# A change to a kernel

A Trainium2 kernel in Tile. Each change is traced through the code before it is run; then its result is given, and at the end why.

## The inputs

From the reference program:

~~~python
D_MODEL = 2048
BATCH = 1
SEQ = 256
DEPTH = 2
CHUNK = 64
Q_BLOCK = 128
N_A = DEPTH // 2
N_B = DEPTH - N_A
RWKV_HEAD = 64
RWKV_HEADS = D_MODEL // RWKV_HEAD
DECAY_LORA = max(32, int(round(1.8 * D_MODEL ** 0.5 / 32)) * 32)
AAA_LORA = max(32, int(round(1.8 * D_MODEL ** 0.5 / 32)) * 32)
GN_EPS = 64e-5
DIFF_HEADS = D_MODEL // 256
DIFF_HEAD_DIM = D_MODEL // DIFF_HEADS // 2
SUBLN_EPS = 1e-5
DEEPNORM_ALPHA = (2.0 * DEPTH) ** 0.25
DEEPNORM_BETA = (8.0 * DEPTH) ** -0.25
LN_EPS = 1e-5
DEPTH_2 = 1
NSA_HEADS = 8
NSA_KV_GROUPS = 2
NSA_HG = NSA_HEADS // NSA_KV_GROUPS
NSA_DK = 128
NSA_WIDTH = NSA_HEADS * NSA_DK
KV_W = NSA_KV_GROUPS * NSA_DK
CMP_BLOCK = 32
CMP_STRIDE = 16
SEL_BLOCK = 64
SEL_TOPN = 16
WINDOW = 512
FORCE = 1e4
NEG = -1e30
RET_HEADS = 4
RET_DK = 256
RET_DV = 256
RET_WIDTH = RET_HEADS * RET_DV
RET_CHUNK = 128
ROPE_BASE = 10000.0
GN_EPS_2 = 1e-6
MIX_WIDTH = NSA_WIDTH + RET_WIDTH
T5_BUCKETS = 32
T5_MAX_DIST = 128
D_FF = 4 * D_MODEL
def setup_inputs(seed=0):
    out = dict(first_inputs(seed))
    for name, value in second_inputs(seed + 1).items():
        if name != "x":
            out[name + "_2"] = value
    return out
def setup_inputs(seed=0):
    import zlib
    import numpy as np
    out = dict(_drawn_inputs(seed))
    spreads = {}
    factors = {'a_mu_lora': 3.639,
     'a_w1': 8.0,
     'a_w2': 8.0,
     'a_k_k': 5.708,
     'a_k_a': 3.93,
     'a_gn_g': 4.117,
     'a_gn_b': 8.0,
     'b_lambda': 8.0,
     'b_subln_g': 5.415,
     'cmp_pe_k_2': 8.0,
     'cmp_b1_k_2': 51.568,
     'cmp_b1_v_2': 8.0}
    for name, (base, spread) in spreads.items():
        noise = np.random.default_rng([zlib.crc32(name.encode()), seed]).standard_normal(out[name].shape)
        drawn = base * np.exp(spread * noise) if base else spread * noise
        out[name] = __import__('jax').numpy.asarray(drawn.astype(out[name].dtype))
    for name, factor in factors.items():
        out[name] = (out[name] * factor).astype(out[name].dtype)
    return out
~~~

## The kernel

This version passes the check below. Parts that the changes do not touch are left out, as marked.

~~~python
import math
from contextlib import ExitStack
import numpy as np
import concourse.bass as bass
import concourse.tile as tile
from concourse import mybir
F32 = mybir.dt.float32
FR = mybir.dt.float32r
AF = mybir.ActivationFunctionType
OP = mybir.AluOpType
AX = mybir.AxisListType.X
PS = bass.MemoryType.PSUM
DRAM = bass.MemoryType.DRAM
D = 2048
T = 256
KT = 16
ALPHA = 4.0 ** 0.25
LN_EPS = 1e-5
GN_EPS = 64e-5
# ... lines 20 to 28 stand in the diff
    c = {}
    p = np.arange(128)
    c["ident"] = np.eye(128, dtype=np.float32)
    same = (p[:, None] // 64) == (p[None, :] // 64)
    incl = same & (p[:, None] <= p[None, :])
# ... lines 34 to 40 stand in the diff
    c["id16"] = np.broadcast_to(np.eye(16, dtype=np.float32).reshape(1, 256), (128, 256))
    k = np.arange(256)
    dist = []
    for tt, hi in ((0, 128), (1, 256)):
        q = tt * 128 + p
        d = np.abs(q[:, None] - k[None, :hi]).astype(np.float64)
        dist.append(np.where(k[None, :hi] // 64 <= q[:, None] // 64, d, 1e32))
    c["dist"] = np.concatenate(dist, 1).astype(np.float32)
    inv = 10000.0 ** (-np.arange(0, 256, 2, dtype=np.float64) / 256)
    inv = inv.astype(np.float32).astype(np.float64)
    ang = (np.arange(256, dtype=np.float64)[:, None] * inv[None, :]).astype(np.float32).astype(np.float64)
    c["cos"] = np.cos(ang).reshape(2, 128, 128).transpose(1, 0, 2).reshape(128, 256).astype(np.float32)
    c["sin"] = np.sin(ang).reshape(2, 128, 128).transpose(1, 0, 2).reshape(128, 256).astype(np.float32)
    dec_r = []
    for h in range(4):
        lg = math.log(1.0 - 2.0 ** (-5.0 - h))
        m, q = p[:, None].astype(np.float64), np.arange(256)[None, :]
        full = np.where(q >= m, np.exp(np.maximum(q - m, 0) * lg), 0.0) / 16.0
        dec_r.append(np.concatenate([full, full[:, :128]], 1))
    c["ret"] = np.concatenate(dec_r, 1).astype(np.float32)
    c["v31"] = (p >= 31).astype(np.float32)[:, None]
    off, parts = {}, []
    n = 0
    for name, a in c.items():
        off[name] = (n, a.shape[1])
        parts.append(a)
        n += a.shape[1]
    pack = np.ascontiguousarray(np.concatenate(parts, 1), dtype=np.float32)
    rel = 255 - np.arange(384)
    nn = np.maximum(rel, 0)
    nf = np.maximum(nn, 1).astype(np.float32)
    large = 16 + (np.log(nf / np.float32(16)) / np.float32(np.log(128 / 16)) * np.float32(16)).astype(np.int32)
    large = np.minimum(large, 31)
    bucket = np.where(nn < 16, nn, large)
    onehot = np.zeros((33, 384), np.float32)
# ... lines 76 to 78 left out
    return pack, off, onehot
_PACK, _OFF, _ONEHOT = const_tables()
def body(tc, I, out, dbg=None, stop=99):
    nc = tc.nc
    V, S, G, PE = nc.vector, nc.scalar, nc.gpsimd, nc.tensor
    dbg = dbg or {}
    with ExitStack() as ctx:
        cst = ctx.enter_context(tc.tile_pool(name="cst", bufs=1))
        wr = ctx.enter_context(tc.tile_pool(name="wr", bufs=4))
        hl = ctx.enter_context(tc.tile_pool(name="hl", bufs=4))
        xp = ctx.enter_context(tc.tile_pool(name="xp", bufs=1))
        res = ctx.enter_context(tc.tile_pool(name="res", bufs=1))
        sm = ctx.enter_context(tc.tile_pool(name="sm", bufs=2))
        pa = ctx.enter_context(tc.tile_pool(name="pa", bufs=4, space=PS))
        pm = ctx.enter_context(tc.tile_pool(name="pm", bufs=4, space=PS))
        dr = ctx.enter_context(tc.tile_pool(name="dr", bufs=2, space=DRAM))
        def mbank(*dims):
            t = pm.tile([128, 512], F32, tag="m", name="m")
            if dims:
                n = int(np.prod(dims))
                names = "abcd"[:len(dims)]
                return t[:, :n].rearrange(
                    f"p ({' '.join(names)}) -> p {' '.join(names)}", **{k: v for k, v in zip(names, dims)})
            return t
# ... lines 103 to 105 left out
        def const(name, pool=cst, eng=None):
            o, n = _OFF[name]
            t = pool.tile([128, n], F32, tag="c_" + name, name="c_" + name)
            (eng or S).dma_start(t, I["consts"][:, o:o + n])
            return t
        def load(pool, name, src, shape, eng=None, **kw):
            t = pool.tile(shape, F32, tag=name, name=name, **kw)
            (eng or S).dma_start(t, src)
            return t
        def bc_rows(src, n):
            return bass.AP(tensor=src.tensor, offset=src.offset, ap=[[0, 128], [1, n]])
# ... lines 117 to 121 left out
        S.copy(warm, mhalf)
        lnc = cst.tile([128, 15, KT], F32, name="lnc")
        def rpow(dst, src, n):
            G.tensor_tensor(dst, src, mhalf.to_broadcast([128, n]), op=OP.pow)
        def transpose(dst, src, n=128):
            PE.transpose(dst, src, ident[:n, :n])
# ... lines 128 to 134 left out
        def split_from(hlx, g, ks, ts, src):
            h, l = hlx.h[g][:, ks, ts], hlx.l[g][:, ks, ts]
            S.copy(h, src)
            V.tensor_sub(l, src, h.bitcast(F32))
        def tok_to_hl(hlx, g, src, tts=(0, 1)):
            if hlx.h[g] is None:
                hlx.alloc(g)
            for tt in tts:
                p = mbank(4, 128)
                for i in range(4):
                    transpose(p[:, i], src[:, tt, 128 * i:128 * i + 128])
                split_from(hlx, g, slice(0, 4), slice(128 * tt, 128 * tt + 128), p)
# ... lines 147 to 156 left out
        def in_turn(gens):
            live, waiting = [], list(gens)
            while live or waiting:
                if waiting:
                    live.append(waiting.pop(0))
                live = [g for g in live if next(g, "end") is None]
                if live or waiting:
                    yield
# ... lines 165 to 167 left out
        def dense(hlx, w, n=512, ks=None, hook=None):
            acc = [pa.tile([128, 512], F32, tag="acc", name="acc") for _ in range(2)]
            ks = ks or list(range(KT))
            for q in range(0, len(ks), 2):
# ... lines 172 to 174 left out
                for i in range(2):
                    wh = hl.tile([128, 512], FR, tag="wh", name="wh")[:, :n]
                    wl = hl.tile([128, 512], FR, tag="wl", name="wl")[:, :n]
                    S.copy(wh, r[:, i])
                    V.tensor_sub(wl, r[:, i], wh.bitcast(F32))
                    k = ks[q + i]
                    g, kk = divmod(k, 4)
                    first, last = q + i == 0, q + i == len(ks) - 1
                    for tt in range(2):
                        sl = slice(128 * tt, 128 * tt + 128)
                        a, b = hlx.h[g][:, kk, sl], hlx.l[g][:, kk, sl]
                        o = acc[tt][:, :n]
                        PE.matmul(o, a, wh, start=first, stop=False)
                        PE.matmul(o, a, wl, start=False, stop=False)
                        PE.matmul(o, b, wh, start=False, stop=last)
# ... lines 190 to 193 left out
        def norm_between(hlo, w, evac, finish, hlx, src, gain, offset, w_next, wp):
            def tr(g, tt):
                def go(acc):
                    if hlx.h[g] is None:
                        hlx.alloc(g)
                    p = mbank(4, 128)
# ... lines 200 to 202 left out
                    for i in range(4):
                        c = slice(4 * g + i, 4 * g + i + 1)
                        if offset is None:
                            S.activation(y[:, i], p[:, i], AF.Copy, scale=gain[:, c])
                        else:
                            S.activation(y[:, i], p[:, i], AF.Identity, scale=gain[:, c], bias=offset[:, c])
                    split_from(hlx, g, slice(0, 4), slice(128 * tt, 128 * tt + 128), y)
# ... lines 210 to 224 left out
        def residual_ln(res_block, dst):
            stats = sm.tile([128, 2, 4, 6], F32, tag="st", name="st", bufs=1)
# ... lines 227 to 240 left out
        def gain_rows(dst, gain, offset, after=None):
            for j in range(4):
                for tt in range(2):
                    def piece(j=j, tt=tt):
                        d = dst[:, tt, 512 * j:512 * j + 512]
                        E = (G, V)[j % 2]
                        E.tensor_mul(d, d, gain[j])
                        E.tensor_add(d, d, offset[j])
                        if after:
                            after(tt, j)
                    side.append(piece)
# ... lines 252 to 261 left out
        def lag_block(hlx, w, store, hooks, place=0):
            lag = min(LAG, len(store) + 2)
            acc = [pa.tile([128, 512], F32, tag="acc", name="acc") for _ in range(2)]
            parts = {}
            def products(tt, k):
                g, kk = divmod(k, 4)
                sl = slice(128 * tt, 128 * tt + 128)
                a, b = hlx.h[g][:, kk, sl], hlx.l[g][:, kk, sl]
                wh, wl = parts[k]
                PE.matmul(acc[tt], a, wh, start=k == 0, stop=False)
                PE.matmul(acc[tt], a, wl, start=False, stop=False)
                PE.matmul(acc[tt], b, wh, start=False, stop=k == KT - 1)
            for step in range(KT + lag):
# ... lines 275 to 277 left out
                if step < KT:
# ... lines 279 to 286 left out
                        wh = hl.tile([128, 512], FR, tag="wh", name="wh")
                        wl = hl.tile([128, 512], FR, tag="wl", name="wl")
                    S.copy(wh, raw[:, step % 2])
                    V.tensor_sub(wl, raw[:, step % 2], wh.bitcast(F32))
                    parts[step] = wh, wl
                    products(0, step)
                if step >= lag:
                    products(1, step - lag)
# ... lines 295 to 301 left out
        with ExitStack() as actx:
            ap1 = actx.enter_context(tc.tile_pool(name="ap1", bufs=1))
            ap2 = actx.enter_context(tc.tile_pool(name="ap2", bufs=2))
# ... lines 305 to 307 left out
            for g in range(4):
                if g % 2 == 0:
                    x2g = ap1.tile([128, 2, 4, T], F32, tag=f"AT{g // 2}", name="xg")
                xg.append(x2g[:, g % 2])
# ... lines 312 to 318 left out
            for g in range(4):
                xx = ap2.tile([128, 4, T], F32, tag=("ZR", "KBt")[g // 2], name="xxg", bufs=(3, 2)[g // 2])
                xxg.append(xx)
                E = G if g else V
                for i in range(0, 4, 2):
                    E.tensor_sub(xx[:, i:i + 2, 1:], xg[g][:, i:i + 2, :T - 1], xg[g][:, i:i + 2, 1:])
                    E.tensor_scalar(xx[:, i:i + 2, 0:1], xg[g][:, i:i + 2, 0:1], -1.0, None, op0=OP.mult)
            turns = [0]
            def mix_place():
                turns[0] += 1
                tag = ("ms", "M", "Y", "sig", "Ei")[turns[0] % 5]
                return ap1.tile([128, 2, T], F32, tag=tag, name="ms")
            def mix(dst, x, xx, which, k):
                V.scalar_tensor_tensor(dst, xx, muP[:, which, k:k + 1], x, op0=OP.mult, op1=OP.add)
            def mix_pair(which, q):
                ms = mix_place()
                g, h = divmod(q, 2)
# ... lines 336 to 338 left out
            def mixed(which, ahead=8):
                hx = HL()
                def pair(q):
                    if q % 2 == 0:
                        hx.alloc(q // 2)
                    split_from(hx, q // 2, slice(2 * (q % 2), 2 * (q % 2) + 2), slice(0, T), mix_pair(which, q))
                left = list(range(ahead, 8))
# ... lines 346 to 353 left out
            def mixed_again(which):
                hx = HL()
                for q in range(8):
                    xt = ap2.tile([128, 2, T], F32, tag="k0", name="xt")
                    S.dma_start(xt, I["xT"][:, 2 * q:2 * q + 2])
                    xx = ap1.tile([128, 2, T], F32, tag="xx", name="xx")
# ... lines 360 to 363 left out
                    ms = ap1.tile([128, 2, T], F32, tag="ms", name="ms")
                    for i in range(2):
                        mix(ms[:, i], xt[:, i], xx[:, i], which, 2 * q + i)
                    split_from(hx, q // 2, slice(2 * (q % 2), 2 * (q % 2) + 2), slice(0, T), ms)
# ... lines 368 to 370 left out
            def r_block(j, hook=None):
                acc = dense(hx, I["w_r"][j], hook=hook)
                rT = ap1.tile([128, 4, T], F32, tag="E", name="rT")
                def turn(tt, e):
                    p = mbank(4, 128)
# ... lines 376 to 381 left out
                for tt in range(2):
                    e = ap2.tile([128, 512], F32, tag="k0", name="ev")
                    S.copy(e, acc[tt])
                    soon.append(lambda tt=tt, e=e: turn(tt, e))
            hw = ap1.tile([97, T], F32, name="hw")
            ha = ap1.tile([96, T], F32, name="ha")
            V.memset(hw[96:97], 1.0)
            pt = [mbank(256), mbank(256)]
            def low_rank(q, li):
                w1 = ap1.tile([128, 2, 128], F32, tag="pr", name="lw1")
                S.dma_start(w1, I[("w1", "a1")[li]][:, 2 * q:2 * q + 2])
                wp = ap1.tile([128, 2, 2, 128], FR, tag=("f", "tha")[li], name="lwp")
                S.copy(wp[:, 0], w1)
                V.tensor_sub(wp[:, 1], w1, wp[:, 0].bitcast(F32))
                ms = mix_pair(4 + li, q)
                mh = ap2.tile([128, 2, T], FR, tag="k1", name="mh")
                ml = ap2.tile([128, 2, T], FR, tag="yb", name="ml")
                S.copy(mh, ms)
                V.tensor_sub(ml, ms, mh.bitcast(F32))
                for i in range(2):
                    for n, (a, b) in enumerate(((0, mh), (0, ml), (1, mh))):
                        PE.matmul(pt[li], wp[:, a, i], b[:, i], start=q + i + n == 0, stop=q == 7 and i + n == 3)
            def low_rank_end():
                S.activation(hw[:96], pt[0][:96], AF.Tanh)
                S.copy(ha, pt[1][:96])
# ... lines 407 to 409 left out
            for q in range(8):
                for li in range(2):
                    side.append(lambda q=q, li=li: low_rank(q, li))
                    side.append(lambda: None)
            side.append(low_rank_end)
            for j in range(1, 4):
                r_block(j)
            a0h = ap1.tile([128, KT], F32, name="a0h")
            kah = ap1.tile([128, KT], F32, name="kah")
            kab = ap1.tile([128, KT], F32, name="kab")
# ... lines 420 to 422 left out
            rkm = ap1.tile([128, KT + 24, 2], F32, name="rkm")[:, :KT]
# ... lines 424 to 426 left out
            hx, _ = mixed(1)
            def k_block(j):
                acc = dense(hx, I["w_k"][j])
                kkb = ap1.tile([128, 512], F32, tag="xx", name="kkb")
                S.dma_start(kkb, bc_rows(I["k_k"][512 * j:512 * j + 512], 512))
                kT = ap1.tile([128, 4, T], F32, tag="E", name="kT")
                kkT = ap1.tile([128, 4, T], F32, tag="KB", name="kkT")
                def turn(tt, w, src, dst, cp):
                    p = mbank(4, 128)
# ... lines 436 to 441 left out
                for tt in range(2):
                    k0 = ap2.tile([128, 8, 64], F32, tag="k0", name="k0")
                    k1 = ap2.tile([128, 512], F32, tag="k1", name="k1")
                    k0f = k0.rearrange("p a n -> p (a n)")
                    V.tensor_mul(k0f, acc[tt], kkb)
                    S.copy(k1, acc[tt])
                    sq = ap1.tile([128, 8, 64], F32, tag="sq8", name="sq8")
                    S.activation(sq, k0, AF.Square)
                    ss = sm.tile([128, 8], F32, tag="ss", name="ss")
                    V.reduce_sum(ss, sq, axis=AX)
                    V.tensor_scalar(ss, ss, 1e-24, None, op0=OP.max)
                    rpow(ss, ss, 8)
                    G.tensor_mul(k0, k0, ss[:, :, None].to_broadcast([128, 8, 64]))
                    soon.append(lambda tt=tt, k1=k1: turn(tt, 1, k1, kT, S.copy))
                    later.append(lambda tt=tt, k0f=k0f: turn(tt, 2, k0f, kkT, V.tensor_copy))
                soon.extend(later)
            for j in range(4):
                k_block(j)
            hx, _ = mixed(2)
            vs = []
            def v_block(j, hook):
                acc = dense(hx, I["w_v"][j], hook=hook)
# ... lines 464 to 471 stand in the diff
            S.dma_start(trif, I["consts"][:, _OFF["tri"][0]:_OFF["mask_a"][0]])
            S.copy(tri, trif)
            d2s = [da.tile([2, 16, 4160], F32, name=f"d2_{i}") for i in range(2)]
            zt = ap1.tile([128, 1040], F32, tag="AT0", name="zt")
# ... lines 476 to 481 stand in the diff
                cols = slice(256 * gi, 256 * gi + 256)
                rkl = load(ap2, "rkl", rkd[gi // 2][:, :, u], [128, 3, 2, T], S)
                rj, kg, kkg = rkl[:, 0], rkl[:, 1], rkl[:, 2]
                w2 = load(ap2, "w2", I["w2"][:, :, cols], [97, 2, 256], S)
                zp = mbank(2, 256)
                for tt in range(2):
                    PE.matmul(zp[:, tt], hw[:, 128 * tt:128 * tt + 128], w2[:, 0], start=True, stop=True)
                sl = ap1.tile([128, 2, 256], FR, tag="tha", name="sl")
                sig = ap1.tile([128, 2, 256], F32, name="sig")
                S.activation(sig, zp, AF.Tanh, scale=0.5)
                V.tensor_scalar(sig, sig, 0.5, 0.5, op0=OP.mult, op1=OP.add)
                sh = ap1.tile([128, 2, 256], FR, tag="f", name="sh")
                S.copy(sh, sig)
                V.tensor_sub(sl, sig, sh.bitcast(F32))
                yield 0.9
                E = ap1.tile([128, 2, 2, 2, 128], F32, tag="E", name="E")
                Ei = ap1.tile([128, 2, 2, 128], F32, tag="Ei", name="Ei")
                dec = math.exp(-0.5)
                for ct in range(2):
                    ep = mbank(2, 2, 128)
                    for tt in range(2):
                        for i, part in enumerate((sh, sl)):
                            PE.matmul(ep[:, tt], part[:, tt, 128 * ct:128 * ct + 128], tri, start=i == 0, stop=i == 1)
                    S.activation(E[:, ct], ep, AF.Exp, scale=-dec)
                    S.activation(Ei[:, ct], ep[:, :, 0], AF.Exp, scale=dec)
                PC = sm.tile([128, 2, 4], F32, tag="PC", name="PC", bufs=4)
                V.tensor_copy(PC.rearrange("p c (t e) -> p c t e", t=2), E[:, :, :, 0, 63::64])
                yield 0.9
                zp = mbank(2, 256)
                tha = ap1.tile([128, 2, 256], F32, tag="tha", name="tha")
                f = ap1.tile([128, 2, 256], F32, tag="f", name="f")
                for ct in range(2):
                    PE.matmul(zp[:, ct], w2[:96, 1, 128 * ct:128 * ct + 128], ha, start=True, stop=True)
                for ct in range(2):
                    c = c0 + ct
                    S.activation(tha[:, ct], zp[:, ct], AF.Tanh, bias=a0h[:, c:c + 1], scale=0.5)
                    V.tensor_scalar(f[:, ct], tha[:, ct], kah[:, c:c + 1], kab[:, c:c + 1],
                                    op0=OP.mult, op1=OP.add)
                yield 0.9
                KB = ap1.tile([128, 2, 2, 4, 64], F32, tag="KB", name="KB")
                ZR = ap2.tile([128, 2, 2, 4, 64], F32, tag="ZR", name="ZR", bufs=3)
                q4 = lambda t: t.rearrange("p c t (e n) -> p (c t) e n", e=2)
                KBs = KB.rearrange("p c t s n -> p (c t) s n")
                ZRs = ZR.rearrange("p c t s n -> p (c t) s n")
                c4 = lambda t: t.rearrange("p c (t e n) -> p (c t) e n", t=2, e=2)
                kp = f
                V.tensor_mul(kp, kg, f)
                V.tensor_mul(KBs[:, :, 0::3], c4(kp), q4(Ei))
                ba = tha
                V.scalar_tensor_tensor(ba, tha, 1.0, kkg, op0=OP.add, op1=OP.mult)
# ... lines 532 to 552 stand in the diff
                        PE.matmul(bp[:, tt, 2 * ct:2 * ct + 2], rj[:, ct, 128 * tt:128 * tt + 128],
                                  rkm[:, 2 * gi + ct], start=True, stop=True)
                bon = sm.tile([128, 2, 4], F32, tag="bon", name="bon", bufs=4)
                V.tensor_copy(bon, bp)
                d1 = dr.tile([16, 4160], F32, tag="d1", name="d1")
                ATe = AT.rearrange("p a (t e) n -> p (a t) e n", e=2)
# ... lines 559 to 565 stand in the diff
                blk = [[1040, 64], [64, 16], [1, 16]]
                nc.sync.dma_start(A16, bass.AP(tensor=d1.tensor, offset=d1.offset, ap=blk))
                G.tensor_copy(X16[:, 0].rearrange("p a b -> p (a b)"), id16)
                for s in range(15):
                    n, w = 15 - s, s + 1
                    G.tensor_mul(pr[:, :n, :w], A16[:, s, s + 1:, None].to_broadcast([64, n, w]),
                                 X16[:, 0, s:s + 1, :w].to_broadcast([64, n, w]))
                    G.tensor_add(X16[:, 0, s + 1:, :w], X16[:, 0, s + 1:, :w], pr[:, :n, :w])
                G.tensor_copy(X16[:, 1], X16[:, 0].rearrange("p a b -> p b a"))
                d2 = d2s[gi % 2]
                for v in range(2):
                    G.dma_start(bass.AP(tensor=d2.tensor, offset=d2.offset + v * 66560, ap=blk), X16[:, v])
                W["p", gi] = dict(KB=KB, ZR=ZR, AT=AT, ATe=ATe, PC=PC, bon=bon, d2=d2)
                yield 0.1
            def wkv_products(gi, W, KB, ZR, AT, ATe, PC, bon, d2):
                KBt = ap2.tile([128, 2, 4, 128], F32, tag="KBt", name="KBt")
                for ct in range(2):
                    p = mbank(4, 128)
                    for i in range(4):
# ... lines 585 to 590 stand in the diff
                    nc.sync.dma_start(xd[B].rearrange("p v m t -> p (v m) t"),
                                bass.AP(tensor=d2.tensor, offset=d2.offset + 4160 * eo,
                                        ap=[[64, 64], [8320, 16], [1, 64]]))
                if gi == 0:
# ... lines 595 to 656 stand in the diff
                        for ct in range(2):
                            PE.matmul(sp[:, ct], KBt[:, ct, ci], VU[:, tt, eo, 2 * ct:2 * ct + 2],
                                      start=True, stop=True)
                        Sn = ap2.tile([128, 2, 128], F32, tag="St", name="St")
                        src = sp
                        if ci:
                            V.tensor_add(Sn, sp, St)
                            src = Sn
# ... lines 665 to 689 stand in the diff
                V.tensor_add(y8, y8, st[:, 0, :, None].to_broadcast([128, 8, 64]))
                V.tensor_scalar(st[:, 1], st[:, 1], 1.0 / 64, GN_EPS, op0=OP.mult, op1=OP.add)
                rpow(st[:, 1], st[:, 1], 8)
                E.tensor_mul(y8, y8, st[:, 1, :, None].to_broadcast([128, 8, 64]))
                gn = ap2.tile([128, 2, 256], F32, tag="k1", name="gn")
                G.dma_start(gn, bass.AP(tensor=I["gn"].tensor, offset=I["gn"].offset + 256 * gi,
                                        ap=[[0, 128], [D, 2], [1, 256]]))
                y2 = yb.rearrange("p t a n -> p t (a n)")
                E.tensor_mul(y2, y2, gn[:, 0:1].to_broadcast([128, 2, 256]))
                E.tensor_add(y2, y2, gn[:, 1:2].to_broadcast([128, 2, 256]))
                for tt in range(2):
                    V.tensor_mul(vg[:, tt], vg[:, tt], bon[:, tt, :, None].to_broadcast([128, 4, 64]))
                E.tensor_add(vo[:, :, cols], vo[:, :, cols], y2)
                yield 0.1
            def g_block(j, hook=None, before=None):
                acc = dense(hx, I["w_g"][j], hook=hook)
                before()
                for tt in range(2):
                    th = ap2.tile([128, 512], F32, tag="k0", name="th")
                    S.activation(th, acc[tt], AF.Tanh, scale=0.5)
                    V.scalar_tensor_tensor(th, th, 1.0, acc[tt], op0=OP.add, op1=OP.mult)
                    o = vo[:, tt, 512 * j:512 * j + 512]
                    V.scalar_tensor_tensor(o, o, 0.5, th, op0=OP.mult, op1=OP.mult)
            W = {}
            def begin(gi):
                return wkv_prepare(gi, W)
            def products(gi):
                yield from wkv_products(gi, W, **W.pop(("p", gi)))
            def run(gi):
                while len(vs) <= gi // 2:
                    yield None
                yield from wkv_run(gi, W, **W.pop(gi))
            def finish(gi):
                yield from wkv_finish(gi, **W.pop(("f", gi)))
                W["done"] = gi
# ... lines 725 to 730 stand in the diff
                    m = min(live, key=lambda x: (x[0], x[1]))
                    try:
                        w = next(m[2])
                        m[0] += (w or 0) / m[3]
                        yield w
                    except StopIteration:
                        live.remove(m)
# ... lines 738 to 751 stand in the diff
                yield from finish(7)
            steps = program()
            state = dict(spent=0.0, given=0.0)
            def step():
                try:
                    w = next(steps)
                    state["spent"] = max(state["spent"], state["given"]) if w is None else state["spent"] + w
                    return True
                except StopIteration:
                    return False
            def hook():
                state["given"] += PLAN / (8 * KT)
                while state["spent"] < state["given"] and step():
                    pass
            for j in range(4):
                v_block(j, hook)
            hx = mixed_again(3)
            def done_to(gi):
                while W.get("done", -1) < gi:
# ... lines 771 to 782 left out
        with tc.tile_pool(name="lna", bufs=2) as wp:
            def res_a(tt, j):
                xr = load(wp, "xr", I["x"][128 * tt:128 * tt + 128, 512 * j:512 * j + 512], [128, 512], G, bufs=4)
# ... lines 786 to 791 left out
        def silu_gate(o, acc, wp, scale=None, half=0.5):
            th = wp.tile([128, 512], F32, tag="th", name="th")
            S.activation(th, acc, AF.Tanh, scale=half)
            if scale is not None:
                z = wp.tile([128, 512], F32, tag="gz", name="gz")
                S.activation(z, acc, AF.Copy, scale=scale)
# ... lines 798 to 800 left out
        def block_T(dst, acc, wp, scale=None):
            def turn(tt, e):
                p = mbank(4, 128)
# ... lines 804 to 806 left out
            for tt in range(2):
                e = wp.tile([128, 512], F32, tag="ev", name="ev")
                if scale is None:
                    S.copy(e, acc[tt])
                else:
                    S.activation(e, acc[tt], AF.Copy, scale=scale[:, tt:tt + 1])
                soon.append(lambda tt=tt, e=e: turn(tt, e))
        x2 = x1
        hx2 = HL()
        yp_ = ctx.enter_context(tc.tile_pool(name="yp", bufs=1))
        with ExitStack() as bctx:
# ... lines 818 to 820 left out
            lamp = load(b1, "lamp", bc_rows(I["lam"], 512), [128, 512], G)
# ... lines 822 to 824 left out
            V.reduce_sum(lm[:, 0:2], lv[:, :, 0], axis=AX)
# ... lines 826 to 829 left out
            sub = load(b1, "sub", bc_rows(I["subln"], 256), [128, 256], G)
# ... lines 831 to 839 left out
            for j in range(4):
                acc = dense(hx1, I["w_vb"][j])
                for tt in range(2):
                    S.copy(vt[:, tt, 512 * j:512 * j + 512], acc[tt])
# ... lines 844 to 846 left out
            def diff_head(h, qT):
# ... lines 848 to 851 left out
                for tt in range(2):
                    nk = 128 * (tt + 1)
                    p = mbank(2, nk)
                    for m in range(2):
                        PE.matmul(p[:, m], qT[:, 2 * (h % 2) + m, 128 * tt:128 * tt + 128], kT[:, 2 * h + m, :nk],
                                  start=True, stop=True)
                    sb = b2.tile([128, 2, 256], F32, tag="sb", name="sb", bufs=4)[:, :, :nk]
                    V.scalar_tensor_tensor(sb, p, scale,
                                           bias[:, None, 128 * tt:128 * tt + nk].to_broadcast([128, 2, nk]),
# ... lines 861 to 863 left out
                    V.reduce_max(mx[:, 0:2], sb, axis=AX)
                    V.tensor_scalar(mx[:, 0:2], mx[:, 0:2], -1.0, None, op0=OP.mult)
                    for m in range(2):
                        S.activation(sb[:, m], sb[:, m], AF.Exp, bias=mx[:, m:m + 1], accum_out=sums[:, m:m + 1])
# ... lines 868 to 871 left out
                    sbs.append(sb)
                yield
                yield
                for tt in range(2):
                    pT = mbank(2, 128)
# ... lines 877 to 880 left out
                    aTs.append(aT)
                yield
                for tt in range(2):
                    o = mbank(256)
                    for k in range(tt + 1):
                        PE.matmul(o, aTs[tt][:, k], vt[:, k, 256 * h:256 * h + 256], start=k == 0, stop=k == tt)
                    oe = b2.tile([128, 256], F32, tag="oe", name="oe")
                    junk = b2.tile([128, 256], F32, tag="junk", name="junk")
                    S.copy(oe, o)
                    S.activation(junk, o, AF.Square, accum_out=ss[:, tt:tt + 1])
                    ops.append(oe)
# ... lines 892 to 896 left out
            for j in range(4):
# ... lines 898 to 900 left out
                for h in (2 * j, 2 * j + 1):
                    heads.append(diff_head(h, qT))
                side.append(stepped(in_turn(heads)))
            hob = HL()
            for j in range(4):
# ... lines 906 to 910 left out
                soon.append(lambda j=j: tok_to_hl(hob, j, ob[:, :, 512 * j:512 * j + 512]))
# ... lines 912 to 914 left out
        def rms_stats(parts, n=2):
            r = sm.tile([128, n], F32, tag=f"rms{n}", name="rms")
            V.reduce_sum(r, parts, axis=AX)
# ... lines 918 to 920 left out
        def square_part(src, tt, j, parts, wp):
            junk = wp.tile([128, 512], F32, tag="ev", name="jk")
            S.activation(junk, src[:, tt, 512 * j:512 * j + 512], AF.Square, accum_out=parts[:, tt, j:j + 1])
        ssC = cst.tile([128, 3, 2, 4], F32, name="ssC")
        with tc.tile_pool(name="lnb", bufs=2) as wp:
# ... lines 926 to 934 left out
        with ExitStack() as cctx:
# ... lines 936 to 945 left out
            oneh = load(c1, "oneh", I["onehot"], [33, 384], G)
# ... lines 947 to 950 left out
            def t5_table():
                p = mbank(384)
                PE.matmul(p[:8], t5t, oneh, start=True, stop=True)
                V.tensor_copy(t5s, p[:8])
                G.dma_start(t5d, t5s)
                G.dma_start(t5r, bass.AP(tensor=t5d.tensor, offset=t5d.offset, ap=[[0, 128], [384, 8], [1, 384]]))
                G.dma_start(T5, bass.AP(tensor=t5r.tensor, offset=t5r.offset + 127,
                                        ap=[[8 * 384 - 1, 128], [384, 8], [1, 256]]))
            G.dma_start(v31, I["consts"][:, _OFF["v31"][0]:_OFF["v31"][0] + 1])
# ... lines 960 to 963 left out
            cw2 = load(c1, "cw2", I["cmp_w2"], [128, 2, 128], G)
# ... lines 965 to 983 left out
            def compress(kv):
                hp = mbank(2, 15)
                def fetch(i):
                    nc.sync.dma_start(cw1[:, i % 2], I["cmp_w1"][kv, :, 4 * i:4 * i + 4])
                def piece(i):
                    if i == 0:
                        for ver in range(2):
                            V.tensor_add(cAB[:, ver].rearrange("p g (n l) -> p g n l", l=16),
                                         cT[:, 2 * kv:2 * kv + 2].rearrange("p g (n l) -> p g n l", l=16),
                                         peT[:, kv, None, None, 16 * ver:16 * ver + 16].to_broadcast([128, 2, 16, 16]))
# ... lines 994 to 997 left out
                    for l in range(4 * i, 4 * i + 4):
                        ver, lo = divmod(l, 16)
                        src = cAB[:, ver].rearrange("p g (n l) -> p g n l", l=16)
                        PE.matmul(hp, cw1[:, i % 2, l % 4], src[:, :, ver:ver + 15, lo], start=l == 0, stop=l == 31)
# ... lines 1002 to 1012 left out
                def finish():
                    if kv == 0:
                        p = mbank(2, 15)
                        PE.matmul(p, cw2[:, 0], z[:, 2], start=True, stop=True)
                        V.tensor_copy(kcT[:, :, :15], p)
                    else:
                        p = mbank(2, 128)
                        for g in range(2):
                            PE.matmul(p[:15, g], z[:, 2, g], cw2[:, 1], start=True, stop=True)
# ... lines 1022 to 1025 left out
            def gate_products():
                whl = c1.tile([128, 2 * KT, 2, 32], FR, tag="rt0", name="whl")[:, :KT]
                S.copy(whl[:, :, 0], wg)
                V.tensor_sub(whl[:, :, 1], wg, whl[:, :, 0].bitcast(F32))
                p = mbank(256)
                for k in range(KT):
                    g, kk = divmod(k, 4)
                    PE.matmul(p[:64], whl[:, k], hx2.h[g][:, kk], start=k == 0, stop=k == KT - 1,
                              skip_group_check=True)
                    PE.matmul(p[:32], whl[:, k, 0], hx2.l[g][:, kk], start=False, stop=k == KT - 1,
                              skip_group_check=True)
                S.copy(gT, p[:64])
            def gate_finish():
                for tt in range(2):
                    p = mbank(64)
# ... lines 1041 to 1049 left out
            for i in range(2):
                acc = dense(hx2, I["w_in0"][3 + i])
                for tt in range(2):
                    e = c2.tile([128, 512], F32, tag="ev", name="ev")
                    S.activation(e[:, :256], acc[tt][:, :256], AF.Copy, scale=rs2[:, tt:tt + 1])
                    S.activation(vcat[:, i, tt], acc[tt][:, 256:], AF.Copy, scale=rs2[:, tt:tt + 1])
                    def turn_k(i=i, tt=tt, e=e):
                        p = mbank(2, 128)
# ... lines 1058 to 1060 left out
                    soon.append(turn_k)
# ... lines 1062 to 1143 left out
            def ret_head(h):
# ... lines 1145 to 1158 left out
                st = sm.tile([128, 2, 6], F32, tag="rst", name="rst")
# ... lines 1160 to 1195 left out
        with tc.tile_pool(name="d1", bufs=1) as d1, tc.tile_pool(name="d2", bufs=2) as d2:
# ... lines 1197 to 1216 left out
        with ExitStack() as mctx:
# ... lines 1218 to 1221 left out
            def up(qd):
# ... lines 1223 to 1323 left out
~~~

## The check

Each version is built for the chip and then run in the instruction-level simulator with its race detector on. The run must end, and the outputs must be finite and agree with the reference within bounds. A version can fail by a data race, a semaphore race, a deadlock, NaN or inf, wrong values, a read of memory that it has not written, or a refusal by the build. The simulator fills memory that was never written with NaN and refuses most reads of bytes that still belong to an earlier tile. Tile gives a tile its slot at its first write; tiles of one tag take their slots in the order in which the code first writes them, while other ready work may be reordered; a deadlock over slots is found when the kernel is built.

## Change 1, to the kernel above

~~~diff
--- before.py
+++ after.py
@@ -20,9 +20,9 @@
 RMS_EPS = 1e-6
 LAM_INIT = 0.8 - 0.6 * math.exp(-0.3)
 MASKED = -1e30
-PLAN = 203.0
-SP = ((0.0, 0.2), (0.2, 0.8), (0.6, 0.8))
-PAUSE = 8.0
+PLAN = 230.0
+SP = ((0.5, 0.7), (0.2, 0.8), (0.6, 0.8))
+SLOW = 4.0
 AHEAD = 2
 LAG = 10
 def const_tables():
@@ -34,7 +34,7 @@
     excl = same & (p[:, None] < p[None, :])
     c["tri"] = np.concatenate([incl, excl], 1).astype(np.float32)
     s, t = p[:, None] % 64, np.arange(64)[None, :]
-    c["mask_a"] = np.concatenate([s < t, s <= t], 1).astype(np.float32)
+    c["mask_a"] = np.concatenate([s <= t, s < t, s <= t], 1).astype(np.float32)
     r = p[:, None] % 64
     c["off"] = (r // 16 > t // 16).astype(np.float32)
     c["bdiag"] = same.astype(np.float32)
@@ -464,8 +464,10 @@
                 for tt in range(2):
                     S.copy(vo[:, tt, 512 * j:512 * j + 512], acc[tt])
                 vs.append(j)
-            tables = load(ap1, "tables", I["consts"][:, _OFF["mask_a"][0]:_OFF["id16"][0]], [128, 320])
-            mask_a, off, bdiag = tables[:, 0:128], tables[:, 128:192], tables[:, 192:320]
+            tables = load(ap1, "tables", I["consts"][:, _OFF["mask_a"][0]:_OFF["id16"][0]], [128, 384])
+            off, bdiag = tables[:, 192:256], tables[:, 256:384]
+            mask_a = bass.AP(tensor=tables.tensor, offset=tables.offset,
+                             ap=[list(tables.ap[0]), [0, 2], [64, 2], [1, 128]])
             id16 = load(ap1, "id16", I["consts"][0:64, _OFF["id16"][0]:_OFF["id16"][0] + 256], [64, 256])
             tri = ap1.tile([128, 256], FR, name="tri")
             trif = ap1.tile([128, 256], F32, tag="pr", name="trif")
@@ -476,6 +478,7 @@
             G.memset(zt, 0.0)
             for d2 in d2s:
                 G.dma_start(bass.AP(tensor=d2.tensor, offset=d2.offset, ap=[[1040, 128], [1, 1040]]), zt)
+            zc, rc = (slice(64, 128), slice(0, 64)), (slice(0, 64), slice(64, 128))
             def wkv_prepare(gi, W):
                 c0 = 2 * gi
                 u = slice(2 * (gi % 2), 2 * (gi % 2) + 2)
@@ -532,21 +535,25 @@
                 V.scalar_tensor_tensor(KBs[:, :, 1:3].rearrange("p a s n -> p a (s n)"),
                                        ba.rearrange("p c (t n) -> p (c t) n", t=2), -0.5,
                                        Ei.rearrange("p c t n -> p (c t) n"), op0=OP.mult, op1=OP.mult)
-                V.tensor_mul(ZRs[:, :, 0::2], c4(kkg), q4(E[:, :, :, 1]))
-                V.tensor_mul(ZRs[:, :, 1::2], c4(rj), q4(E[:, :, :, 0]))
+                V.tensor_mul(ZRs[:, :, 1:3].rearrange("p a s n -> p a (s n)"),
+                             kkg.rearrange("p c (t n) -> p (c t) n", t=2),
+                             E[:, :, :, 1].rearrange("p c t n -> p (c t) n"))
+                V.tensor_mul(ZRs[:, :, 0::3], c4(rj), q4(E[:, :, :, 0]))
                 V.tensor_mul(rj, rj, kp)
                 yield 0.1
                 AT = ap1.tile([128, 4, 4, 128], F32, tag=f"AT{gi % 3}", name="AT")
-                for ch in range(4):
-                    ct, h = divmod(ch, 2)
-                    hb = slice(64 * h, 64 * h + 64)
-                    p = mbank(4, 128)
+                for ct in range(2):
+                    ps = [mbank(4, 128) for _ in range(2)]
                     for ci in range(4):
                         tt, eo = divmod(ci, 2)
-                        PE.matmul(p[:, ci], KB[hb, ct, tt, 2 * eo:2 * eo + 2], ZR[hb, ct, tt, 2 * eo:2 * eo + 2],
-                                  start=True, stop=True)
-                    V.tensor_mul(AT[:, ch], p, mask_a[:, None, :].to_broadcast([128, 4, 128]))
-                    yield 0.9
+                        for h in range(2):
+                            hb = slice(64 * h, 64 * h + 64)
+                            PE.matmul(ps[h][:, ci], KB[hb, ct, tt, 2 * eo:2 * eo + 2],
+                                      ZR[hb, ct, tt, 2 * eo:2 * eo + 2], start=True, stop=True)
+                    for h in range(2):
+                        V.tensor_mul(AT[:, 2 * ct + h].rearrange("p (t e) n -> p t e n", e=2),
+                                     ps[h].rearrange("p (t e) n -> p t e n", e=2), mask_a)
+                    yield 1.2
                 bp = mbank(2, 4)
                 for tt in range(2):
                     for ct in range(2):
@@ -559,7 +566,7 @@
                 for eo in range(2):
                     B = slice(64 * (1 - eo), 64 * (1 - eo) + 64)
                     nc.sync.dma_start(bass.AP(tensor=d1.tensor, offset=d1.offset + 4160 * eo,
-                                              ap=[[64, 64], [8320, 8], [1, 64]]), ATe[B, :, eo, 0:64])
+                                              ap=[[64, 64], [8320, 8], [1, 64]]), ATe[B, :, eo, zc[eo]])
                 A16 = ap1.tile([64, 16, 16], F32, tag="A16", name="A16")
                 X16 = ap1.tile([64, 2, 16, 16], F32, tag="X16", name="X16")
                 pr = ap1.tile([64, 16, 16], F32, tag="pr", name="pr")
@@ -585,6 +592,15 @@
                         transpose(p[:, i], KB[:, ct, i // 2, 2 * (i % 2):2 * (i % 2) + 2])
                     S.copy(KBt[:, ct], p)
                 yield 0.9
+                Zt = ap1.tile([128, 2, 2, 128], F32, tag="Zt", name="Zt")
+                for ct in range(2):
+                    p = mbank(4, 128)
+                    for i in range(4):
+                        transpose(p[:, i], ZR[:, ct, i // 2, 2 * (i % 2):2 * (i % 2) + 2])
+                    for eo in range(2):
+                        B = slice(64 * (1 - eo), 64 * (1 - eo) + 64)
+                        (S.copy, V.tensor_copy)[eo](Zt[B, ct], p[B, eo::2])
+                yield 0.9
                 xd = ap1.tile([128, 2, 8, 64], F32, tag="xd", name="xd")
                 for eo in range(2):
                     B = slice(64 * (1 - eo), 64 * (1 - eo) + 64)
@@ -595,62 +611,71 @@
                     dump("AT", AT)
                     dump("KBt", KBt)
                     dump("ZR", ZR)
-                W[gi] = dict(AT=AT, ATe=ATe, ZR=ZR, KBt=KBt, PC=PC, bon=bon, xd=xd)
+                W[gi] = dict(AT=AT, ATe=ATe, ZR=ZR, KBt=KBt, PC=PC, bon=bon, xd=xd, Zt=Zt)
                 yield 0.1
-            def wkv_run(gi, W, AT, ATe, ZR, KBt, PC, bon, xd):
+            def wkv_run(gi, W, AT, ATe, ZR, KBt, PC, bon, xd, Zt):
                 cols = slice(256 * gi, 256 * gi + 256)
                 X, XT = xd[:, 0], xd[:, 1]
+                Bs = [slice(64, 128), slice(0, 64)]
+                Ks = [slice(0, 64), slice(64, 128)]
                 def mm8(lhs, rhs):
                     p = mbank(8, 64)
                     for m in range(8):
                         for eo in range(2):
-                            B = slice(64 * (1 - eo), 64 * (1 - eo) + 64)
+                            B = Bs[eo]
                             PE.matmul(p[B, m], lhs(m, eo, B), rhs(m, eo, B), start=True, stop=True)
                     return p
                 of = lambda t: (lambda m, eo, B: t[B, m])
                 M = ap1.tile([128, 8, 64], F32, tag="M", name="M")
                 Y = ap1.tile([128, 8, 64], F32, tag="Y", name="Y")
-                XT2 = ap2.tile([128, 8, 64], F32, tag="XT2", name="XT2")
-                p = mm8(lambda m, eo, B: ATe[B, m, eo, 0:64], of(X))
+                XT2 = ap1.tile([128, 8, 64], F32, tag="XT2", name="XT2")
+                p = mm8(lambda m, eo, B: ATe[B, m, eo, zc[eo]], of(X))
                 V.tensor_mul(M, p, off[:, None, :].to_broadcast([128, 8, 64]))
-                yield 1.3
+                yield 1.1
                 prev = XT
                 for dst in (XT2, Y, XT2):
                     p = mm8(of(M), of(prev))
                     V.tensor_add(dst, p, XT)
                     prev = dst
-                    yield 1.3
+                    yield 1.1
                 if gi == 0:
                     dump("XT2", XT2)
                 VU = ap1.tile([128, 2, 2, 4, 64], F32, tag="VU", name="VU")
                 vg = vo[:, :, cols].rearrange("p t (a n) -> p t a n", a=4)
                 S.copy(VU[0:64, :, 0], vg[0:64])
                 S.copy(VU[64:128, :, 1], vg[64:128])
+                AV = ap1.tile([128, 8, 64], F32, tag="Y", name="AV")
+                p = mm8(lambda m, eo, B: AT[Ks[eo], m // 2, 2 * (m % 2) + eo, zc[eo]],
+                        lambda m, eo, B: vg[Ks[eo], m % 2, m // 2])
+                S.copy(AV, p)
+                yield 1.1
+                p = mbank(2, 2, 2, 64)
+                for ct in range(2):
+                    for tt in range(2):
+                        for eo, h in ((0, 0), (1, 1), (0, 1), (1, 0)):
+                            hb = slice(64 * h, 64 * h + 64)
+                            PE.matmul(p[hb, ct, tt, eo], Zt[Bs[eo], ct, tt, hb], XT2[Bs[eo], 4 * ct + 2 * h + tt],
+                                      start=True, stop=True)
+                for ct in range(2):
+                    V.tensor_copy(ZR[:, ct, :, 1:3], p[:, ct])
+                yield 0.9
+                p = mm8(of(XT2), of(AV))
+                for eo in range(2):
+                    S.copy(VU[Bs[eo], :, eo], p[Bs[eo]].rearrange("p (a t) n -> p t a n", t=2))
+                yield 1.1
                 yb = ap2.tile([128, 2, 4, 64], F32, tag="yb", name="yb")
                 st = sm.tile([128, 4, 8], F32, tag="gst", name="gst")
                 St = None
                 for ci in range(4):
                     tt, eo = divmod(ci, 2)
-                    B = slice(64 * (1 - eo), 64 * (1 - eo) + 64)
-                    K = slice(64 * eo, 64 * eo + 64)
-                    qp = mbank(4, 64)
-                    for ch in range(4):
-                        PE.matmul(qp[B, ch], AT[K, ch, ci, 0:64], vg[K, tt, ch], start=ch == 0,
-                                  stop=ch == 3 and ci == 0, skip_group_check=True)
+                    B, K = Bs[eo], Ks[eo]
+                    zp = mbank(4, 64)
                     if ci:
                         for ct in range(2):
-                            PE.matmul(qp[B, 2 * ct:2 * ct + 2], ZR[:, ct, tt, 2 * eo], St[:, ct],
-                                      start=False, stop=ct == 1, skip_group_check=True)
-                    Q = ap2.tile([128, 4, 64], F32, tag="Q", name="Q")
-                    S.copy(Q[B], qp[B])
-                    yield 0.7
-                    up = mbank(4, 64)
-                    for ch in range(4):
-                        PE.matmul(up[B, ch], XT2[B, 2 * ch + tt], Q[B, ch], start=True, stop=True)
-                    S.copy(VU[B, tt, eo], up[B])
-                    yield 0.4
-                    if eo == 0:
-                        yp = mbank(4, 64)
+                            PE.matmul(zp[:, 2 * ct:2 * ct + 2], ZR[:, ct, tt, 2 * eo:2 * eo + 2], St[:, ct],
+                                      start=ct == 0, stop=False, skip_group_check=True)
+                        V.tensor_add(VU[B, tt, eo], zp[B], VU[B, tt, eo])
+                        yield 0.6
                     Sn = None
                     if ci < 3:
                         sp = mbank(2, 128)
@@ -665,25 +690,19 @@
                         for ct in range(2):
                             V.scalar_tensor_tensor(Sn[:, ct], src[:, ct], PC[:, ct, ci:ci + 1], bdiag,
                                                    op0=OP.mult, op1=OP.mult)
-                        yield 0.4
-                    for ct in range(2):
-                        if ci:
-                            PE.matmul(yp[K, 2 * ct:2 * ct + 2], ZR[:, ct, tt, 2 * eo + 1], St[:, ct],
-                                      start=ct == 0, stop=False, skip_group_check=True)
-                        for ch in (2 * ct, 2 * ct + 1):
-                            PE.matmul(yp[K, ch], AT[:, ch, ci, 64:128], VU[:, tt, eo, ch],
-                                      start=ci == 0 and ch == 0, stop=ch == 3, skip_group_check=True)
+                    for ch in range(4):
+                        PE.matmul(zp[K, ch], AT[:, ch, ci, rc[eo]], VU[:, tt, eo, ch],
+                                  start=ci == 0 and ch == 0, stop=ch == 3, skip_group_check=True)
+                    S.copy(yb[K, tt], zp[K])
                     St = Sn
-                    if eo == 1:
-                        for ch in range(4):
-                            S.activation(yb[:, tt, ch], yp[:, ch], AF.Copy, accum_out=st[:, 0, 4 * tt + ch:4 * tt + ch + 1])
-                    yield 0.7
+                    yield 1.1
                 W["f", gi] = dict(yb=yb, st=st, bon=bon, vg=vg)
             def wkv_finish(gi, yb, st, bon, vg):
                 cols = slice(256 * gi, 256 * gi + 256)
                 E = V if gi == 7 else G
                 y8 = yb.rearrange("p t a n -> p (t a) n")
                 sq = ap1.tile([128, 8, 64], F32, tag="sq8", name="sq8")
+                V.reduce_sum(st[:, 0], y8, axis=AX)
                 V.tensor_scalar(st[:, 0], st[:, 0], -1.0 / 64, None, op0=OP.mult)
                 for i in range(8):
                     S.activation(sq[:, i], y8[:, i], AF.Square, bias=st[:, 0, i:i + 1], accum_out=st[:, 1, i:i + 1])
@@ -725,6 +744,9 @@
             def chain(*gs):
                 for g in gs:
                     yield from g
+            def slow(g, by):
+                for w in g:
+                    yield w and w * by
             def merge(*gs):
                 live = [[a, i, g, t / (b - a)] for i, (g, t, a, b) in enumerate(gs)]
                 while live:
@@ -738,14 +760,14 @@
             def program():
                 while soon or side:
                     yield None
-                yield from chain(begin(0), products(0), begin(1))
-                yield PAUSE
+                yield from slow(begin(0), SLOW)
+                yield from slow(merge((begin(1), 6.3, 0.0, 0.7), (products(0), 1.9, 0.8, 1.0)), SLOW)
                 for gi in range(8):
-                    gs = [(run(gi), 13.6, 0.0, 1.0)]
+                    gs = [(run(gi), 13.7, 0.0, 1.0)]
                     if gi + 1 < 8:
-                        gs.append((products(gi + 1), 1.0, *SP[0]))
+                        gs.append((products(gi + 1), 1.9, *SP[0]))
                     if gi + 2 < 8:
-                        gs.append((begin(gi + 2), 6.5, *SP[1]))
+                        gs.append((begin(gi + 2), 6.3, *SP[1]))
                     if gi:
                         gs.append((finish(gi - 1), 0.1, *SP[2]))
                     yield from merge(*gs)
~~~

### Trace

1. The hunks, in order:
   - Constants: `PLAN` 230, `SP[0]` becomes (0.5, 0.7), and `PAUSE` is replaced by `SLOW`.
   - `mask_a` grows from 128 to 192 columns.
   - `tables` becomes [128, 384], and `mask_a` is a hand-built overlapping AP.
   - New slice tuples `zc` and `rc`.
   - `wkv_prepare`: ZR slot order becomes r, z, z, r. AT products use two "m" banks per `ct`, with yields of 1.2.
   - d1 store: reads `zc[eo]`.
   - `wkv_products`: new tile `Zt` (ap1, one slot), two more "m" banks and one more yield of 0.9.
   - `wkv_run`: `XT2` moves to ap1. `AV` uses tag "Y". ZR slots 1:3 are rewritten, `zp` replaces `qp`/`up`/`yp`, and tag "Q" is gone.
   - `wkv_finish`: a `reduce_sum` fills `st[:, 0]`.
   - `slow` is added, and `program` gets a new order and new weights.

2. Masks. The pack order is mask_a 192, off 64, bdiag 128, which sums to 384, so `off` at 192:256 and `bdiag` at 256:384 are right. The AP `[0, 2], [64, 2], [1, 128]` gives columns 0..127 (<=, <) for e=0 and 64..191 (<, <=) for e=1. ZR slots 0,1 are r,z for eo=0 and slots 2,3 are z,r for eo=1. The masks match, and so do `zc` and `rc`. The largest column is 191, inside 384.

3. ZR writes. `ZRs[:, :, 1:3]` flattened is [128, 4, 128]. `kkg` split as (c t) n and `E[:, :, :, 1]` with c step 512 and t step 256 have the same shape. Slot 1 gets times 0..63 and slot 2 gets 64..127. `0::3` takes [128, 4, 2, 64], as the KB line does. This closes.

4. Space. `tables` adds 256 bytes and `Zt` adds 2048. `XT2` gives back 2048, and the "Q" line shown gives back 2048. Nothing grows.

5. Values in `wkv_run`. KB rows for eo=0 are k then b, and for eo=1 b then k. Hence `Ks` picks the k rows and `Bs` the b rows in `AT[Ks[eo], ..., zc[eo]]`, with output on `Bs`. For ci=0, `zp` gets its first matmul at `zp[K, 0]` with `start=True`. For ci>0, the `ct == 0` matmul clears the bank on all four quadrants, and the later `zp[K]` matmuls add to the r rows. VU's B rows are seeded by the `S.copy(VU[Bs[eo], :, eo], ...)` loop before `V.tensor_add` reads them. The K rows are the v copies. This closes.

6. PSUM in the ZR rewrite. The order `((0, 0), (1, 1), (0, 1), (1, 0))` issues lhs rows 0-63 to columns 64-127, then rows 64-127 to columns 64-127, into one bank `p`. Could these overlap? The Trainium skill's PSUM page says different row tiles may not access one bank and quadrant at the same time, and that software must order them. Tile gives two TensorE instructions queue order only, which is not enough across row tiles. This is a possible bank conflict, met only if the kernel builds and runs. In `mm8`, rows and columns change together, so those pairs stay in different quadrants.

7. Zt lifetime. `wkv_run` yields 1.1 × 5 = 5.5 before Zt is read, position 5.5/13.7 = 0.401. `products(gi+1)` starts at 0.5. The reader comes first in code order, so one slot is enough here.

8. KB lifetime. `KB = ap1.tile([128, 2, 2, 4, 64], F32, tag="KB", name="KB")` has one slot (`ap1` has bufs=1). It is read in `wkv_prepare` and again in `wkv_products` by `transpose(p[:, i], KB[:, ct, i // 2, ...])`. Is KB(gi) still read after KB(gi+1) is written in code order? In the old order `chain(begin(0), products(0), begin(1))` it is not: products(0) precedes begin(1). In the old loop, products(gi+1) runs in 0.0..0.2 and begin(gi+2) starts at 0.2.

9. The new priming is `merge((begin(1), 6.3, 0.0, 0.7), (products(0), 1.9, 0.8, 1.0))`. Rates from `t / (b - a)`: begin(1) has 6.3/0.7 = 9. Its pieces start at 0, 0.1, 0.2, then the KB piece at 2.7/9 = 0.3, AT ct=0 at 2.8/9 = 0.311, AT ct=1 at 0.444, and the tail at 5.2/9 = 0.578. Its printed yields sum to 5.3, so it ends at 0.589. products(0) stands at 0.8, and `min(live, ...)` picks the smaller. All of begin(1) is therefore emitted before any line of products(0). `slow` only scales the yielded weight outside `merge`, so it does not alter this order.

10. The dependencies that follow:
    - KB(1)'s first write, `V.tensor_mul(KBs[:, :, 0::3], ...)`, needs the only "KB" slot. It waits for the release of KB(0), which depends on all of KB(0)'s accessors.
    - The last accessors of KB(0) are the transposes in products(0). They write a `p = mbank(4, 128)` of tag "m".
    - begin(1)'s `ps = [mbank(4, 128) for _ in range(2)]` tiles, also of tag "m", are first written earlier in the code, by matmuls whose operand is KB(1).

    Could the transposes go first by reordering? Tiles of one tag are first written in code order, so products(0)'s `p` cannot be written before begin(1)'s `ps`. Those need KB(1), KB(1) needs KB(0) released, and KB(0) needs `p`. The cycle closes. Four "m" slots do not help, since the order and not the count binds.

11. Does anything break it? No hunk gives "KB" a second slot. ZR has three slots and AT has three tags, so only KB was left single. The E-stage tiles of begin(1) do not read KB.

12. The steady loop, for gi=0. begin(2) has rate 6.3/0.6 = 10.5 and starts at 0.2. Its KB piece is at 0.457 and AT ct=0 is at 0.467. products(1) starts at 0.5. AT ct=0's "m" tiles are again emitted before the transposes of KB(1), so the same cycle recurs for every gi up to 5. For gi=6 there is no begin(8), so no new KB is written.

13. `finish`: `reduce_sum(st[:, 0], y8)` reads `yb`, filled for all (K, tt) by `S.copy(yb[K, tt], zp[K])`. It comes before the scale by -1/64, so it is sound.

14. Weighing. The slot cycle on "KB" against the order of tag "m" is present on every schedule and is met while the kernel is built, at the priming merge. The row-tile overlap of step 6 is only possible and would come later. The forecast is a deadlock over slots, found at build.

Verdict before the run: it deadlocks (chance of passing: 5 in 100).

### Result

The version deadlocked.

~~~text
DeadlockException: Deadlock detected!
Tile gn_4904 (needed by I-4905, InstDMACopy from kernel.py::714) is waiting for a slot of tag 'k1' of pool 'ap2' (bufs=2); all of that tag's slots are held by gn_3828, gn_4406.
Tile VU_3602 (needed by I-3603, InstTensorCopy from kernel.py::645) is waiting for a slot of tag 'VU' (without tag= or offset=, a tile's tag is its name) of pool 'ap1' (bufs=1); all of that tag's slots are held by VU_3132.
Tile rkl_3540 (needed by I-3541, InstDMACopy from kernel.py::113) is waiting for a slot of tag 'rkl' (without tag= or offset=, a tile's tag is its name) of pool 'ap2' (bufs=2); all of that tag's slots are held by rkl_2647, rkl_3060.
Tile w2_4030 (needed by I-4031, InstDMACopy from kernel.py::113) is waiting for a slot of tag 'w2' (without tag= or offset=, a tile's tag is its name) of pool 'ap2' (bufs=2); all of that tag's slots are held by w2_3062, w2_3542.
Tile KB_2754 (needed by I-2757, InstTensorTensor from kernel.py::532) is waiting for a slot of tag 'KB' (without tag= or offset=, a tile's tag is its name) of pool 'ap1' (bufs=1); all of that tag's slots are held by KB_2507.
Tile X16_3373 (needed by I-3376, InstTensorCopy from kernel.py::575) is waiting for a slot of tag 'X16' (without tag= or offset=, a tile's tag is its name) of pool 'ap1' (bufs=1); all of that tag's slots are held by X16_2865.
Tile th_5612 (needed by I-5613, InstActivation from kernel.py::728) is waiting for a slot of tag 'k0' of pool 'ap2' (bufs=2); all of that tag's slots are held by th_4927, th_4931.
Tile acc_6353 (needed by I-6361, InstMatmult from kernel.py::187) is waiting for a slot of tag 'acc' (without tag= or offset=, a tile's tag is its name) of pool 'pa' (bufs=4); all of that tag's slots are held by acc_4935, acc_4936, acc_5620, acc_5621.
[cut]
~~~

## Trying a fix

Steps 8 to 12 found this: KB_2754, needed at kernel.py::532, waits for the one 'KB' slot, held by KB_2507. The message is cut. A repair must place each `products` reader before the next KB write; moving the schedule costs no memory, unlike a second slot.

~~~diff
--- before.py
+++ after.py
@@ -22,5 +22,5 @@
 MASKED = -1e30
 PLAN = 230.0
-SP = ((0.5, 0.7), (0.2, 0.8), (0.6, 0.8))
+SP = ((0.43, 0.63), (0.2, 0.8), (0.6, 0.8))
 SLOW = 4.0
 AHEAD = 2
@@ -762,5 +762,5 @@
                     yield None
                 yield from slow(begin(0), SLOW)
-                yield from slow(merge((begin(1), 6.3, 0.0, 0.7), (products(0), 1.9, 0.8, 1.0)), SLOW)
+                yield from slow(merge((begin(1), 6.3, 0.0, 0.7), (products(0), 1.9, 0.2, 0.6)), SLOW)
                 for gi in range(8):
                     gs = [(run(gi), 13.7, 0.0, 1.0)]
~~~

In the priming the KB transposes come at 0.2, before the KB write at 0.3. In the loop they come at 0.43, before 0.457. The Zt write follows at 0.525, after its last reader of the previous group at 0.401, and xd follows at 0.619. No tile grows. The margins are narrow but fixed by the yields. The remaining risk is a fault hidden by the deadlock, such as the early read of `zp` or the row-tile order of step 6. Chance of passing: 82 in 100.

The patched version failed with a data race.

~~~text
PsumBankConflict: PSUM bank conflict (core 0): PE WRITE(m_3175) and the earlier PE WRITE(m_3175) both use PSUM bank 6, partitions 64-95, and nothing orders them: the earlier instruction is PE instruction #1380 and engine PE is only synchronized with PE instructions through #1344. PSUM collision: two Tensor Engine matmuls from different row tiles (stationary operands at SBUF partitions 0 and 64, tiling mode 64x64) write the same PSUM bank quadrant (partitions 64-127 and 64-127) without ordering. The PE array runs different row tiles of one tiling mode concurrently; on trn2 this is NRT error 1004 (PSUM_COLLISION) at 4 or more fp32 columns per matmul and silently wrong sums at 1-2 columns. Order the two with a semaphore wait, or put them on different banks. (neuron-cc's scheduler fences such pairs, in a pass concourse does not run; Tile serializes the accesses to each PSUM bank.)
[cut]
~~~

### A second try, on top of the first

The run shows that the slot deadlock is gone and a second fault, possible in step 6, now shows. The message is cut: two PE writes to m_3175, stationary operands at partitions 0 and 64, share PSUM bank 6, partitions 64-95, unordered. In the ZR rewrite, (eo, h) = (1, 1) reads rows 0-63 and (0, 1) reads rows 64-127; both write `p[hb, ...]` at 64-127. (0, 0) and (1, 0) likewise meet at 0-63. The single `p = mbank(2, 2, 2, 64)` sets it off, since queue order does not order row tiles. A repair must give each row tile, hence each `eo`, its own bank. Reordering the four pairs cannot do that. In `mm8` different rows write different quadrants, and the AT products already use one bank per `h`.

~~~diff
--- before.py
+++ after.py
@@ -650,13 +650,13 @@
                 S.copy(AV, p)
                 yield 1.1
-                p = mbank(2, 2, 2, 64)
+                pz = [mbank(2, 2, 64) for _ in range(2)]
                 for ct in range(2):
                     for tt in range(2):
                         for eo, h in ((0, 0), (1, 1), (0, 1), (1, 0)):
                             hb = slice(64 * h, 64 * h + 64)
-                            PE.matmul(p[hb, ct, tt, eo], Zt[Bs[eo], ct, tt, hb], XT2[Bs[eo], 4 * ct + 2 * h + tt],
+                            PE.matmul(pz[eo][hb, ct, tt], Zt[Bs[eo], ct, tt, hb], XT2[Bs[eo], 4 * ct + 2 * h + tt],
                                       start=True, stop=True)
-                for ct in range(2):
-                    V.tensor_copy(ZR[:, ct, :, 1:3], p[:, ct])
+                for eo in range(2):
+                    V.tensor_copy(ZR[:, :, :, 1 + eo], pz[eo])
                 yield 0.9
                 p = mm8(of(XT2), of(AV))
~~~

Each bank now takes matmuls of one row tile only, and the two copies still fill ZR slots 1 and 2 with the same values. The piece needs two of four "m" slots and frees both before its yield, when no `zp` is open, so no slot cycle is added. The remaining risk is another fault in `wkv_run` that this stop hid, such as the read of `zp` between its matmuls; the flags and bits there recount correctly. Chance of passing: 85 in 100.

The patched version passed the check.

The check passes with separate banks for the two row tiles in the ZR rewrite, which confirms that reading of the conflict; the patched version was not run on a chip. The patches cure both faults for the check without a wait or a larger tile. They give up part of the new spacing: products(0) now runs among begin(1)'s pieces, and the loop's products start at 0.43. Neither schedule edit was tested alone. Both tries name one repair as a must where others exist. A second "KB" slot would also break the slot cycle, at the price of memory, and so would placing the reader after the next KB write but before the first "m" bank filled from it. A wait between the two row tiles, as the message names, would also order their writes.

## Why change 1 failed

The first rule comes from the code and the stated Tile rule: `KB` has one slot (`ap1` has bufs=1), and tiles of one tag are first written in code order. So the last reader of KB(gi), whose output takes an "m" bank, must be emitted before the code that fills "m" banks from KB(gi+1). The original kernel was protected by `chain(begin(0), products(0), begin(1))` and `SP[0]` of (0.0, 0.2).

The second fault has its own rule, from the Trainium skill's PSUM page: matmuls of different row tiles may not write one bank and quadrant at the same time, and TensorE queue order does not prevent it. The ZR rewrite is new with the change, so nothing protected it before. The lines nearest to it keep the rule: `mm8` sends different rows to different quadrants.

On a chip. The build stops while the instructions are being ordered, so no program exists and nothing reaches a chip.

The trace in hindsight. Steps 8 to 10 decided the first result, and the message confirms their first edge. Step 10's "m" edge is not in the printed part of the message, and follows from the rule on order within a tag. Step 12's figures recount as 0.457, 0.467 and 0.5. The changed `SP[0]` agrees with it, though a version with only the priming repaired was not run.

Step 6 left the row-tile overlap as only possible; the first try's run reached it and showed that it is real. The patched version gives each `eo` its own bank. Step 7's order still holds there, with the Zt read at 0.401 and the next Zt piece at 0.43 + 0.9/9.5 = 0.525.

To carry over. When a change reschedules interleaved generators, compute the merge positions for each single-slot tile handed between them. If both trips also draw on a shared tag and the last reader's output takes a tile of it, the last reader of one trip must be emitted before the next trip first writes a tile of that tag from work that needs the new single-slot tile. Placing the reader before the next trip's writer is enough for that, and a second slot is another way out. Then check new matmuls that share a bank: different row tiles of one tiling mode need different quadrants, different banks, a wait or an explicit drain.
